# Transformer block: gated linear recurrence, windowed pooling, convolutional gated feed-forward layer

A Trainium2 kernel in Tile, and a series of changes to it. Each change is traced through the code, then its result is given.

TensorE runs each projection's fp32 products as three float32r matmuls on high and low parts that `split` makes with ScalarE and VectorE, accumulating in four two-bank PSUM units of tag `u`. The first phase projects the input while Python generators, paced by `tick` and `pump`, emit the recurrence heads, the pooling groups and the gates. The second phase applies the output projection and the first normalisation, transposes the result with `hidden`, and runs the up-projection as seven block products per pair, interleaved with the generators `prep`, `pair` and `post`. The last phase loads the gated rows back from the DRAM tiles `gd`, accumulates the down-projection over six groups into the `z` tiles and normalises them. Tile orders all of this by its dependencies and slots: three `raw` buffers, five `wh`/`wl` pairs, two `ua`/`uv` pairs, and pools that reuse each other's bytes.

## The inputs

The reference program's inputs, by name, type and shape:

~~~text
x: float32 [1, 1024, 1024]
w_in: float32 [1, 1024, 2560]
pool_w: float32 [1, 4, 128, 128]
pool_scale: float32 [1, 512]
hgrn_lb: float32 [2, 512]
hgrn_gnorm: float32 [1, 128]
w_out: float32 [1, 1024, 1024]
ln1_g: float32 [1, 1024]
ln1_b: float32 [1, 1024]
w_up: float32 [1, 1024, 5632]
conv_w: float32 [1, 3, 5632]
conv_b: float32 [1, 5632]
w_down: float32 [1, 2816, 1024]
ln2_g: float32 [1, 1024]
ln2_b: float32 [1, 1024]
~~~

## The kernel

This version passes the check below.

~~~python
from contextlib import ExitStack
import numpy as np
import concourse.bass as bass
import concourse.tile as tile
from concourse import mybir
from concourse._compat import with_exitstack
F32 = mybir.dt.float32
F32R = mybir.dt.float32r
U8 = mybir.dt.uint8
BF16 = mybir.dt.bfloat16
AF = mybir.ActivationFunctionType
ALU = mybir.AluOpType
AX = mybir.AxisListType
P = 128
T = 1024
D = 1024
KT = D // P
NH = 4
CW = 512
NC = T // P
NL = 7
DFF = 2816
NF = DFF // P
GRP = (2,) + (4,) * 5
ALPHA = 2.0 ** 0.25
LN_EPS = 1e-5
RMS_EPS = 1e-6
PK_LB, PK_PS, PK_CW, PK_CB, PK_IC = 0, 8, 12, 12 + 6 * NF, 12 + 8 * NF
PK_GN = PK_IC + 64
PK_LN = PK_GN + 1
PK_N = PK_LN + 2 * KT
SCRATCH = 1024
SPLIT = 5
SPREAD = (1, 3, 5, 6)
WARM = 16
GAPS = (8, 1.0, 4.5, 4, 7, 3.5, 9)
@with_exitstack
def block_kernel(ctx: ExitStack, tc: tile.TileContext, x, xT, w_ct, w_i, pool_w, w_out, w_up, w_down, pk, rows, masks, ident, out):
    nc = tc.nc
    V, A, G, PE = nc.vector, nc.scalar, nc.gpsimd, nc.tensor
    const = ctx.enter_context(tc.tile_pool(name="const", bufs=1))
    lnp = ctx.enter_context(tc.tile_pool(name="lnp", bufs=1))
    small = ctx.enter_context(tc.tile_pool(name="small", bufs=4))
    rawp = ctx.enter_context(tc.tile_pool(name="rawp", bufs=3))
    big = ctx.enter_context(tc.tile_pool(name="big", bufs=1))
    wp = ctx.enter_context(tc.tile_pool(name="wp", bufs=5))
    ps = ctx.enter_context(tc.tile_pool(name="ps", bufs=4, space=bass.MemoryType.PSUM))
    def unit():
        return ps.tile([P, 1024], F32, tag="u", name="u")
    def raw(src, pieces=1):
        r = rawp.tile([P, 1024], F32, tag="raw", name="raw")
        c = 1024 // pieces
        for i in range(pieces):
            nc.sync.dma_start(out=r[:, i * c:(i + 1) * c], in_=src[:, i * c:(i + 1) * c])
        return r
    def split(r, h, l):
        A.activation(out=h, in_=r, func=AF.Copy)
        V.tensor_tensor(out=l, in0=r, in1=h.bitcast(F32), op=ALU.subtract)
    def wpair():
        return wp.tile([P, 1024], F32R, tag="wh", name="wh"), wp.tile([P, 1024], F32R, tag="wl", name="wl")
    def weight(src, pieces=1):
        r = raw(src, pieces)
        h, l = wpair()
        c = 1024 // pieces
        for i in range(pieces):
            s = slice(i * c, (i + 1) * c)
            split(r[:, s], h[:, s], l[:, s])
        return h, l
    halves, whole = [slice(0, 512), slice(512, 1024)], slice(0, 1024)
    def mm3(o, ah, al, bh, bl, start, stop, **kw):
        PE.matmul(o, lhsT=ah, rhs=bh, start=start, stop=False, **kw)
        PE.matmul(o, lhsT=ah, rhs=bl, start=False, stop=False, **kw)
        PE.matmul(o, lhsT=al, rhs=bh, start=False, stop=stop, **kw)
    clock = [0.0]
    sides = []
    def tick(us):
        clock[0] += us
    def side(gen):
        sides.append([clock[0], gen])
    def pump(drain=False):
        while True:
            due = [s for s in sides if drain or s[0] <= clock[0]]
            if not due:
                return
            s = min(due, key=lambda e: e[0])
            try:
                s[0] = max(s[0], clock[0]) + next(s[1])
            except StopIteration:
                sides.remove(s)
    pkt = const.tile([P, PK_N], F32, name="pkt")
    identt = const.tile([P, P], F32, name="identt")
    onest = const.tile([P, P], F32R, name="onest")
    maskt = const.tile([P, NL, 512], U8, name="maskt")
    lbt = const.tile([P, 2, NH], F32, name="lbt")
    epst = const.tile([P, 2], F32, name="epst")
    bh = big.tile([P, KT, T], F32R, name="bh")
    bl = big.tile([P, KT, T], F32R, name="bl")
    hgp = tc.tile_pool(name="hgp", bufs=1)
    hg = hgp.__enter__()
    sets = [[hg.tile([P, 1024], F32, name=f"hg{i}_{j}") for j in range(5)] for i in range(2)]
    kmt = [lnp.tile([P, 1024], F32, tag=n, name=f"km{n}") for n in "gb"]
    yo = [hg.tile([P, 1024], F32, name=f"yo{j}") for j in range(NH)]
    vt = [hg.tile([P, 2, CW], F32, name=f"vt{j}") for j in range(4)]
    def proj_c(u, w, k, n):
        ns = slice(n * 512, (n + 1) * 512)
        ks = slice(k * P, (k + 1) * P)
        mm3(u[:, ns], w[0][:, ks], w[1][:, ks], bh[:, k, ns], bl[:, k, ns], k == 0, k == KT - 1)
    def proj_tile(w, k_outer=False):
        u = unit()
        kn = [(k, n) for k in range(KT) for n in range(2)] if k_outer else [(k, n) for n in range(2) for k in range(KT)]
        for k, n in kn:
            proj_c(u, w, k, n)
            tick(0.65)
            pump()
        return u
    def proj_i(ws):
        for tp in range(4):
            u = unit()
            for hf in range(2):
                ts = slice((2 * tp + hf) * P, (2 * tp + hf + 1) * P)
                o = u[:, hf * 512:(hf + 1) * 512]
                for k in range(KT):
                    ks = slice((k % 2) * 512, (k % 2 + 1) * 512)
                    wh, wl = ws[k // 2]
                    mm3(o, bh[:, k, ts], bl[:, k, ts], wh[:, ks], wl[:, ks], k == 0, k == KT - 1)
                    tick(0.65)
                    pump()
            A.activation(out=vt[tp], in_=u.rearrange("p (a b) -> p a b", a=2), func=AF.Copy)
            done.add(("v", tp))
    done = set()
    def col(c):
        return c // 2 * P + c % 2 * 512
    def vchunk(c, hs):
        j = c // 2 + c % 2 * 4
        return vt[j // 2][:, j % 2, hs]
    def view(t, off, *dims):
        return bass.AP(tensor=t.tensor, offset=off, ap=[[1024, P], *dims])
    def natural(ap, e):
        v = ap.rearrange("p (q e t) -> p q e t", e=2, t=P)[:, :, e, :]
        return v[:, :, ::-1] if e else v
    def stored(ap, e):
        return ap[:, e * 512:(e + 1) * 512].rearrange("p (q t) -> p q t", t=P)
    sumh, suml = (hg.tile([P, 1024], F32R, name=n) for n in ("sumh", "suml"))
    def sums_split(v):
        while "sum" in done:
            yield 0.5
        done.add("sum")
        split(v, sumh, suml)
    def sums():
        done.remove("sum")
        u = unit()
        for n in range(2):
            PE.matmul(u[:, halves[n]], lhsT=onest, rhs=sumh[:, halves[n]], start=True, stop=False)
            PE.matmul(u[:, halves[n]], lhsT=onest, rhs=suml[:, halves[n]], start=False, stop=True)
        tick(0.9)
        return u
    def hgrn_head(h, uf, uq):
        while h >= 2 and ("o", h - 2) not in done:
            yield 0.5
        F, K, Q, QF, sc = sets[h % 2]
        A.activation(out=F, in_=uf, func=AF.Sigmoid)
        V.tensor_scalar(out=F, in0=F, scalar1=lbt[:, 1, h:h + 1], scalar2=lbt[:, 0, h:h + 1], op0=ALU.mult, op1=ALU.add)
        V.tensor_scalar(out=K, in0=F, scalar1=-1.0, scalar2=1.0, op0=ALU.mult, op1=ALU.add)
        A.activation(out=Q, in_=uq, func=AF.Sigmoid)
        V.tensor_tensor(out=Q, in0=uq, in1=Q, op=ALU.mult)
        V.tensor_tensor(out=QF, in0=Q, in1=F, op=ALU.mult)
        V.tensor_tensor(out=Q, in0=Q, in1=K, op=ALU.mult)
        G.memset(sc, 0.0)
        yield GAPS[0] if h else GAPS[6]
        for lv in range(NL):
            hh = 1 << lv
            nb = 256 // hh
            def first(t, run=1, n=None):
                return view(t, 0, [512 + hh, 2], [2 * hh, nb], [run, n or hh])
            def second(t, run=1, n=None):
                return view(t, hh, [512 - hh, 2], [2 * hh, nb], [run, n or hh])
            km = kmt[h % 2][:, halves[lv % 2]]
            A.activation(out=km.rearrange("p (b o t) -> p o b t", o=2, t=hh), in_=first(K), func=AF.Copy)
            yield GAPS[1]
            ul = unit()
            for p in range(4):
                PE.matmul(ul[:, p * P:(p + 1) * P], lhsT=km[:, p * P:(p + 1) * P],
                          rhs=view(QF, p * P + hh, [2 * hh, 64 // hh], [512 - hh, 2], [1, hh]), start=True, stop=True)
            tick(0.9)
            if lv == 0:
                yield from sums_split(Q)
            if lv == 2:
                ud = sums()
                V.copy_predicated(out=sc.rearrange("p (o c) -> p o c", o=2),
                                  mask=maskt[:, 0:1, :].broadcast_to([P, 2, 512]),
                                  data=ud.rearrange("p (o c) -> p o c", o=2))
            V.tensor_tensor(out=first(K), in0=first(K), in1=second(F, 0), op=ALU.mult)
            V.tensor_tensor(out=second(QF), in0=second(QF), in1=first(F, 0), op=ALU.mult)
            o_t = "p (b o t) -> p o b t"
            V.copy_predicated(out=second(sc), mask=maskt[:, lv, :].rearrange(o_t, o=2, t=hh), data=ul[:, :512].rearrange(o_t, o=2, t=hh))
            V.tensor_tensor(out=view(F, 0, [512, 2], [2 * hh, nb]), in0=first(F, 1, 1).squeeze(3), in1=second(F, 1, 1).squeeze(3), op=ALU.mult)
            yield GAPS[2]
        while ("v", 3) not in done:
            yield 1.0
        hs = slice(h * P, (h + 1) * P)
        ut = unit()
        for c in range(NC - 1):
            PE.transpose(out=ut[:, c * P:(c + 1) * P], in_=K[:, col(c):col(c) + P], identity=identt)
        tick(1.0)
        KTr = Q
        A.activation(out=KTr[:, :7 * P], in_=ut[:, :7 * P], func=AF.Copy)
        yield GAPS[3]
        up = unit()
        for c in range(NC - 1):
            PE.matmul(up[:, c * P:(c + 1) * P], lhsT=KTr[:, c * P:(c + 1) * P], rhs=vchunk(c, hs), start=True, stop=True)
        tick(1.5)
        S = K
        V.tensor_copy(out=S[:, 0:P], in_=up[:, 0:P])
        for c in range(1, NC - 1):
            cs = slice(c * P, (c + 1) * P)
            V.scalar_tensor_tensor(out=S[:, cs], in0=S[:, (c - 1) * P:c * P], scalar=F[:, col(c):col(c) + 1], in1=up[:, cs], op0=ALU.mult, op1=ALU.add)
        yield GAPS[4]
        uo = unit()
        for c in range(NC):
            cs = slice(col(c), col(c) + P)
            PE.matmul(uo[:, cs], lhsT=vchunk(c, hs), rhs=sc[:, cs], start=True, stop=c == 0)
            if c:
                PE.matmul(uo[:, cs], lhsT=S[:, (c - 1) * P:c * P], rhs=QF[:, cs], start=False, stop=True)
        tick(3.3)
        sq = F
        A.activation(out=sq, in_=uo, func=AF.Square)
        yield from sums_split(sq)
        yield GAPS[5]
        us = sums()
        rs = Q
        A.activation(out=rs, in_=us, func=AF.Sqrt, scale=1.0 / P, bias=epst[:, 1:2])
        for i in range(4):
            c = slice(i * 256, (i + 1) * 256)
            V.reciprocal(out=rs[:, c], in_=rs[:, c])
            yield 2.0
        V.scalar_tensor_tensor(out=yo[h], in0=uo, scalar=pkt[:, PK_GN:PK_GN + 1], in1=rs, op0=ALU.mult, op1=ALU.mult)
        done.add(("o", h))
    def gate(h, u, sg):
        while h == 2 and ("p", 0) not in done:
            yield 0.5
        A.activation(out=sg, in_=u, func=AF.Sigmoid)
        V.tensor_tensor(out=sg, in0=u, in1=sg, op=ALU.mult)
        while ("o", h) not in done:
            yield 0.5
        V.tensor_tensor(out=yo[h], in0=yo[h], in1=sg, op=ALU.mult)
        done.add(("g", h))
    def pool_group(g, u, bufs, y, need):
        b0, b1, b2 = bufs
        while need not in done or (("p", g + 1) if g < 3 else ("g", 0)) not in done:
            yield 0.5
        for e in range(2):
            A.activation(out=natural(b0, e), in_=stored(u, e), func=AF.Copy)
        cur = b0
        yield 1.0
        for i in range(g + 1):
            w = 1 << i
            nxt = b1 if i % 2 == 0 else b2
            V.tensor_tensor(out=nxt[:, w:], in0=cur[:, w:], in1=cur[:, :T - w], op=ALU.add)
            G.tensor_copy(out=nxt[:, :w], in_=cur[:, :w])
            cur = nxt
            yield 1.3
        w = 2 << g
        G.tensor_tensor(out=cur[:, :16], in0=cur[:, :16], in1=pkt[:, PK_IC + 16 * g:PK_IC + 16 * (g + 1)], op=ALU.mult)
        G.tensor_tensor(out=cur[:, :16], in0=cur[:, :16], in1=b0[:, :16], op=ALU.subtract)
        V.scalar_tensor_tensor(out=cur[:, 16:], in0=cur[:, 16:], scalar=1.0 / w, in1=b0[:, 16:], op0=ALU.mult, op1=ALU.subtract)
        yield 1.3
        dh, dl = wpair()
        split(cur, dh, dl)
        yield 3.0
        gs = slice(g * P, (g + 1) * P)
        u2 = unit()
        for n in range(2):
            ns = slice(n * 512, (n + 1) * 512)
            mm3(u2[:, ns], pwh[:, gs], pwl[:, gs], dh[:, ns], dl[:, ns], True, True)
        tick(1.3)
        A.activation(out=y, in_=u2, func=AF.Identity, scale=pkt[:, PK_PS + g:PK_PS + g + 1])
        done.add(("p", g))
    warm = const.tile([P, 256], BF16, name="warm")
    V.memset(warm, 0.0)
    uw = unit()
    for i in range(WARM):
        PE.matmul(uw[:, :256], lhsT=warm[:, :P], rhs=warm, start=True, stop=True)
    stage = sets[0] + sets[1][2:]
    first, rest = slice(0, P), slice(P, 1024)
    ws = [wpair() for j in range(3)]
    def load(src, r, h, l, c, q=nc.sync):
        q.dma_start(out=r[:, c], in_=src[:, c])
        split(r[:, c], h[:, c], l[:, c])
    def load_w(j, c, q=nc.sync):
        load(w_ct[j], stage[j], *ws[j], c, q)
    def load_x(k, c):
        load(xT[k], stage[3 + k % 5], bh[:, k, :], bl[:, k, :], c)
    load_w(0, first, nc.scalar)
    load_x(0, halves[0])
    load_x(0, halves[1])
    load_w(1, first)
    load_w(2, first)
    load_w(0, rest)
    load_x(1, whole)
    load_w(1, rest)
    load_w(2, rest)
    us = [unit() for j in range(3)]
    for k in range(KT):
        if k >= 2:
            load_x(k, whole)
        if k == KT - 2:
            nc.sync.dma_start(out=pkt, in_=pk)
        if k == KT - 1:
            wq1 = weight(w_ct[3])
        for u, w in zip(us, ws):
            for n in range(2):
                proj_c(u, w, k, n)
    u0, u1, u2 = us
    mraw = sets[1][0][:, :NL * P]
    nc.sync.dma_start(out=mraw, in_=masks)
    nc.sync.dma_start(out=identt, in_=ident)
    for lv in range(NL):
        G.tensor_copy(out=maskt[:, lv, :].rearrange("p (c t) -> p c t", t=P),
                      in_=mraw[:, lv * P:(lv + 1) * P].rearrange("p (o t) -> p o t", o=1).broadcast_to([P, 4, P]))
    ones = sets[1][1][:, :P]
    G.memset(ones, 1.0)
    A.activation(out=onest, in_=ones, func=AF.Copy)
    V.memset(epst[:, 0:1], -0.5)
    V.memset(epst[:, 1:2], RMS_EPS)
    l3 = pkt[:, PK_LB:PK_LB + 8].rearrange("p (r h) -> p r h", r=2)
    mx = small.tile([P, NH], F32, tag="mx", name="mx", bufs=1)
    ex = small.tile([P, 2, NH], F32, tag="ex", name="ex", bufs=1)
    V.tensor_tensor(out=mx, in0=l3[:, 0, :], in1=l3[:, 1, :], op=ALU.max)
    for r in range(2):
        V.tensor_tensor(out=ex[:, r, :], in0=l3[:, r, :], in1=mx, op=ALU.subtract)
    A.activation(out=ex, in_=ex, func=AF.Exp)
    V.tensor_tensor(out=mx, in0=ex[:, 0, :], in1=ex[:, 1, :], op=ALU.add)
    V.reciprocal(out=mx, in_=mx)
    V.tensor_tensor(out=lbt[:, 0, :], in0=ex[:, 0, :], in1=mx, op=ALU.mult)
    V.tensor_scalar(out=lbt[:, 1, :], in0=lbt[:, 0, :], scalar1=-1.0, scalar2=1.0, op0=ALU.mult, op1=ALU.add)
    side(hgrn_head(0, u0, u1))
    wi = [weight(w_i[j]) for j in range(4)]
    pump()
    uq1 = proj_tile(wq1)
    uf1 = u2
    side(hgrn_head(1, uf1, uq1))
    proj_i(wi)
    pwh, pwl = (hg.tile([P, 512], F32R, name=n) for n in ("pwh", "pwl"))
    rp = rawp.tile([P, 1024], F32, tag="raw", name="rawpw")
    nc.sync.dma_start(out=rp[:, :512], in_=pool_w)
    split(rp[:, :512], pwh, pwl)
    ya = [sets[0][3], sets[0][4], sets[1][3], sets[1][4]]
    tmp = [hg.tile([P, 1024], F32, name=f"tmp{j}") for j in range(2)]
    pb = [tmp[0], sets[0][1], sets[0][2]]
    need = [("o", 2), ("o", 2), ("o", 3), ("o", 3)]
    uf = None
    ahead = [weight(w_ct[4])]
    for j in range(4, 16):
        while len(ahead) < 3 and j + len(ahead) < 16:
            ahead.append(weight(w_ct[j + len(ahead)]))
        w = ahead.pop(0)
        u = proj_tile(w, k_outer=j == 15)
        if j < 8:
            if j % 2 == 0:
                uf = u
            else:
                side(hgrn_head(j // 2, uf, u))
        elif 10 <= j < 14:
            side(pool_group(13 - j, u, pb, ya[j - 10], need[j - 10]))
        else:
            h = j - 8 if j < 10 else j - 12
            side(gate(h, u, tmp[h % 2]))
    pump(drain=True)
    for i, g in enumerate((3, 2, 1, 0)):
        split(ya[i], bh[:, g, :], bl[:, g, :])
    for h in range(NH):
        for e in range(2):
            split(stored(yo[h], e), natural(bh[:, 4 + h, :], e), natural(bl[:, 4 + h, :], e))
    hgp.__exit__(None, None, None)
    zd, hd = [[tc.dram_tile([P, D], F32, name=f"{n}{t}") for t in range(NC)] for n in ("zd", "hd")]
    gd = [tc.dram_tile([P, T], F32, name=f"gd{f}") for f in range(NF)]
    tpp = tc.tile_pool(name="tpp", bufs=1, reuse_waits="tile")
    tp = tpp.__enter__()
    th, tlo = (tp.tile([P, 3, 4, 512], F32R, name=n) for n in ("th", "tlo"))
    zpp = tc.tile_pool(name="zpp", bufs=3, reuse_waits="tile")
    zp = zpp.__enter__()
    z = {}
    def row(i, tag):
        r = lnp.tile([P, D], F32, tag=tag, name=f"row{i}")
        nc.sync.dma_start(out=r, in_=rows[i:i + 1, :].broadcast_to([P, D]))
        return r
    def rstd(mv):
        rs = small.tile([P, 1], F32, tag="rs", name="rs")
        G.tensor_scalar(out=rs, in0=mv[:, 1:2], scalar1=LN_EPS, scalar2=None, op0=ALU.add)
        G.tensor_tensor(out=rs, in0=rs, in1=epst[:, 0:1], op=ALU.pow)
        return rs
    late_shift = []
    def layer_norm(zt, gam, bet, st6, how, sink=None, last=False):
        mv = small.tile([P, 2], F32, tag="mv", name="mv")
        V.bn_aggr(out=mv, in_=st6.rearrange("p a b -> p (a b)"))
        rs = rstd(mv)
        while late_shift:
            late_shift.pop()()
        if how == "spread":
            V.scalar_tensor_tensor(out=zt, in0=zt, scalar=mv[:, 0:1], in1=gam, op0=ALU.subtract, op1=ALU.mult)
            A.activation(out=zt, in_=zt, func=AF.Identity, scale=rs)
            def shift(c):
                G.tensor_tensor(out=zt[:, c], in0=zt[:, c], in1=bet[:, c], op=ALU.add)
                nc.sync.dma_start(out=sink[:, c], in_=zt[:, c])
            if last:
                shift(halves[0])
                late_shift.append(lambda: shift(halves[1]))
            else:
                shift(whole)
            return
        parts = halves if how == "halves" else [slice(0, D)]
        for c in parts:
            V.scalar_tensor_tensor(out=zt[:, c], in0=zt[:, c], scalar=mv[:, 0:1], in1=gam[:, c], op0=ALU.subtract, op1=ALU.mult)
        if how == "halves":
            parts = [halves[0], slice(512, 768), slice(768, 1024)]
        for c in parts:
            V.scalar_tensor_tensor(out=zt[:, c], in0=zt[:, c], scalar=rs, in1=bet[:, c], op0=ALU.mult, op1=ALU.add)
            if sink is not None:
                nc.sync.dma_start(out=sink[:, c], in_=zt[:, c])
    def stats(zt, c, st6):
        V.bn_stats(out=st6[:, c.start // 512, :], in_=zt[:, c])
    w_rows = [None] * KT
    wop = tc.tile_pool(name="wop", bufs=1, side="right", reuse_waits="tile")
    wo_pool = wop.__enter__()
    def out_weight(k):
        if k < 5:
            return weight(w_out[k])
        r = raw(w_out[k])
        h, l = (wo_pool.tile([P, 1024], F32R, name=f"wo{n}{k}") for n in "hl")
        split(r, h, l)
        return h, l
    def out_proj(us, tl, seq=None, at=None):
        for i, (k, ns_) in enumerate(seq or [(k, (0, 1)) for k in range(KT)]):
            if at is not None and i == at[0]:
                at[1]()
            if w_rows[k] is None:
                w_rows[k] = out_weight(k)
            wh, wl = w_rows[k]
            for u, t in zip(us, tl):
                ts = slice(t * P, (t + 1) * P)
                for n in ns_:
                    ns = slice(n * 512, (n + 1) * 512)
                    mm3(u[:, ns], bh[:, k, ts], bl[:, k, ts], wh[:, ns], wl[:, ns], k == 0, k == KT - 1)
    first_half = {}
    def scaled(o, u):
        for k in range(KT):
            ks = slice(k * P, (k + 1) * P)
            A.activation(out=o[:, ks], in_=u[:, ks], func=AF.Identity, scale=pkt[:, PK_LN + k:PK_LN + k + 1],
                         bias=pkt[:, PK_LN + KT + k:PK_LN + KT + k + 1])
    def blocks(ap):
        return ap.rearrange("p (k t) -> p k t", t=P)
    def hidden(t):
        ut = unit()
        for k in range(KT):
            PE.transpose(out=ut[:, k * P:(k + 1) * P], in_=z[t][:, k * P:(k + 1) * P], identity=identt)
        ts = slice(t * P, (t + 1) * P)
        if t < 4:
            r = first_half[t] = zp.tile([P, 1024], F32, tag="fh", name="fh", bufs=2)
            scaled(r, ut)
            split(blocks(r), bh[:, :, ts], bl[:, :, ts])
            return
        r = first_half.pop(t - 4)
        q = lnp.tile([P, 1024], F32, tag="g", name="hq")
        d = lnp.tile([P, 1024], F32, tag="b", name="hd")
        scaled(q, ut)
        lo, hi = halves
        s = slice(ts.start - 512, ts.stop - 512)
        V.tensor_tensor(out=d[:, lo], in0=r[:, lo], in1=q[:, lo], op=ALU.subtract)
        V.scalar_tensor_tensor(out=d[:, hi], in0=q[:, hi], scalar=-1.0, in1=d[:, lo], op0=ALU.mult, op1=ALU.subtract)
        split(blocks(d[:, hi]), th[:, 0, :, s], tlo[:, 0, :, s])
        split(blocks(d[:, lo]), bh[:, 0:4, ts], bl[:, 0:4, ts])
        V.tensor_tensor(out=r[:, lo], in0=q[:, hi], in1=q[:, lo], op=ALU.subtract)
        split(blocks(r[:, lo]), th[:, 1, :, s], tlo[:, 1, :, s])
        V.tensor_tensor(out=r[:, hi], in0=r[:, hi], in1=d[:, hi], op=ALU.add)
        split(blocks(r[:, hi]), th[:, 2, :, s], tlo[:, 2, :, s])
        split(blocks(q[:, hi]), bh[:, 4:8, ts], bl[:, 4:8, ts])
    def z_load(t):
        z[t] = zp.tile([P, D], F32, tag="z", name="z")
        nc.sync.dma_start(out=z[t], in_=x[t])
    def norm1(u, t, parts=(slice(0, 1024),)):
        st6 = small.tile([P, 2, 6], F32, tag="st6", name="st6")
        for p in parts:
            V.scalar_tensor_tensor(out=z[t][:, p], in0=z[t][:, p], scalar=ALPHA, in1=u[:, p], op0=ALU.mult, op1=ALU.add)
            for c in halves:
                if p.start <= c.start < p.stop:
                    stats(z[t], c, st6)
        mv = small.tile([P, 2], F32, tag="mv", name="mv")
        V.bn_aggr(out=mv, in_=st6.rearrange("p a b -> p (a b)"))
        V.tensor_scalar(out=z[t], in0=z[t], scalar1=mv[:, 0:1], scalar2=rstd(mv), op0=ALU.subtract, op1=ALU.mult)
        nc.sync.dma_start(out=zd[t], in_=z[t])
    raws = {}
    def raw_up(i):
        if i not in raws:
            raws[i] = raw(w_up[i])
        return raws[i]
    late = []
    for tl in ((0, 4, 1), (5,), (2,), (3,), (6,)):
        us = [unit() for t in tl]
        for t in tl:
            z_load(t)
        out_proj(us, tl)
        while len(late) > 1:
            hidden(late.pop(0))
        late += tl
        if tl == (6,):
            z_load(7)
            for i in (0, NF, 1):
                raw_up(i)
            raws[NF + 1] = zp.tile([P, D], F32, tag="z", name="z")
            nc.sync.dma_start(out=raws[NF + 1], in_=w_up[NF + 1])
        for u, t in zip(us, tl):
            norm1(u, t)
    hidden(late.pop(0))
    u7 = unit()
    early, rest = range(5), range(5, KT)
    seq = [(k, (n,)) for ks in (early, rest) for n in range(2) for k in ks]
    out_proj([u7], (7,), seq, (10, lambda: hidden(late.pop(0))))
    wop.__exit__(None, None, None)
    uap = tc.tile_pool(name="uap", bufs=2, side="right", reuse_waits="tile")
    ua = uap.__enter__()
    ops, outs = {}, {}
    lo, hi = halves
    def parts(w):
        return [[e[:, c] for e in w] for c in halves]
    def prep(f):
        ra, rv = raw_up(f), raw_up(NF + f)
        w = wpair()
        split(ra, *w)
        o = ops[f] = {}
        o["11"], o["12"] = parts(w)
        yield
        s1 = ua.tile([P, 512], F32, tag="s1", name="s1")
        V.tensor_tensor(out=s1, in0=rv[:, lo], in1=rv[:, hi], op=ALU.add)
        V.tensor_tensor(out=rv[:, lo], in0=ra[:, lo], in1=rv[:, lo], op=ALU.add)
        yield
        V.tensor_tensor(out=ra[:, lo], in0=s1, in1=ra[:, lo], op=ALU.add)
        V.tensor_tensor(out=ra[:, hi], in0=ra[:, lo], in1=ra[:, hi], op=ALU.add)
        yield
        w = wpair()
        split(ra, *w)
        o["s2"], o["s4"] = parts(w)
        yield
        w = wpair()
        split(rv, *w)
        o["s3"], o["22"] = parts(w)
        yield
        o["s1"] = [ua.tile([P, 512], F32R, tag=f"w1{n}", name=f"w1{n}", bufs=1) for n in "hl"]
        split(s1, *o["s1"])
    def prod(o, w, b, start, stop):
        for k in range(4):
            ks = slice(k * P, (k + 1) * P)
            mm3(o, w[0][:, ks], w[1][:, ks], b[0][:, k, :], b[1][:, k, :], start and k == 0, stop and k == 3, skip_group_check=True)
    def block(k, n):
        return [e[:, k * 4:(k + 1) * 4, halves[n]] for e in (bh, bl)]
    B11, T1, B21, B22 = block(0, 0), block(0, 1), block(1, 0), block(1, 1)
    T2, T3, T4 = [[e[:, i] for e in (th, tlo)] for i in range(3)]
    def pair(f):
        w = ops[f]
        a, v = outs[f] = [ua.tile([P, T], F32, tag=f"u{n}", name=f"u{n}") for n in "av"]
        u = unit()
        c1, c2 = u[:, lo], u[:, hi]
        prod(c1, w["11"], B11, True, False)
        A.activation(out=a[:, lo], in_=c1, func=AF.Copy)
        yield
        prod(c2, w["12"], B21, True, True)
        V.tensor_tensor(out=a[:, lo], in0=c2, in1=a[:, lo], op=ALU.add)
        yield
        prod(c1, w["s2"], T2, False, False)
        A.activation(out=a[:, hi], in_=c1, func=AF.Copy)
        yield
        u = unit()
        c3, c4 = u[:, lo], u[:, hi]
        prod(c3, w["s1"], T1, True, False)
        yield
        prod(c1, w["s3"], T3, False, True)
        A.activation(out=v[:, lo], in_=c1, func=AF.Copy)
        V.scalar_tensor_tensor(out=v[:, hi], in0=c3, scalar=-1.0, in1=v[:, lo], op0=ALU.mult, op1=ALU.subtract)
        yield
        prod(c4, w["22"], T4, True, True)
        V.tensor_tensor(out=v[:, lo], in0=c4, in1=v[:, lo], op=ALU.subtract)
        yield
        prod(c3, w["s4"], B22, False, True)
        V.tensor_tensor(out=a[:, hi], in0=c3, in1=a[:, hi], op=ALU.add)
    def conv(c, u, ft):
        cw = PK_CW + 3 * ft
        A.activation(out=c, in_=u, func=AF.Identity, scale=pkt[:, cw + 2:cw + 3], bias=pkt[:, PK_CB + ft:PK_CB + ft + 1])
        for j in (1, 0):
            V.scalar_tensor_tensor(out=c[:, 2 - j:], in0=u[:, :T - 2 + j], scalar=pkt[:, cw + j:cw + j + 1], in1=c[:, 2 - j:], op0=ALU.mult, op1=ALU.add)
    def post(f):
        a, v = outs.pop(f)
        cv, ca = (ug.tile([P, T], F32, tag=f"c{n}", name=f"c{n}") for n in "va")
        conv(cv, v, NF + f)
        yield
        yield
        conv(ca, a, f)
        yield
        A.activation(out=ca, in_=ca, func=AF.Gelu_apprx_tanh)
        yield
        V.tensor_tensor(out=ca, in0=ca, in1=cv, op=ALU.mult)
        nc.sync.dma_start(out=gd[f], in_=ca)
    def step(gens, n=1):
        for i in range(n):
            for g in gens:
                next(g, None)
    preps = [prep(f) for f in range(NF)]
    step([preps[0]])
    step([preps[1]])
    step([preps[0]], 2)
    norm1(u7, 7, halves)
    step([preps[0]], 3)
    pairs = [pair(0), pair(1)]
    step(pairs[:1], 2)
    hidden(7)
    step(pairs[1:], 2)
    norm_rows = [row(0, "g"), row(1, "b")]
    def residual():
        for t in range(NC):
            zr = ug.tile([P, D], F32, tag="zr", name="zr", bufs=1)
            G.dma_start(out=zr, in_=zd[t])
            for r, op in zip(norm_rows, (ALU.mult, ALU.add)):
                G.tensor_tensor(out=zr, in0=zr, in1=r, op=op)
                yield
            G.dma_start(out=hd[t], in_=zr)
    res = residual()
    step([pairs[0], preps[1]], 6)
    zpp.__exit__(None, None, None)
    ugp = tc.tile_pool(name="ugp", bufs=2, reuse_waits="tile")
    ug = ugp.__enter__()
    step([pairs[1], post(0), preps[2]], 6)
    for f in range(2, NF - 1):
        step([res])
        step([pair(f), post(f - 1), preps[f + 1]], 7)
    step([res])
    g2, b2 = row(2, "g"), row(3, "b")
    groups, f0 = [], 0
    for n in GRP:
        groups.append(list(range(f0, f0 + n)))
        f0 += n
    wd = [None] * NF
    def down_weight(f):
        if f % 10 < 5:
            wd[f] = weight(w_down[f])
            return
        r = raw(w_down[f])
        wd[f] = [dn.tile([P, 1024], F32R, tag=f"d{n}", name=f"d{n}") for n in "hl"]
        split(r, *wd[f])
    def gated(f):
        r = raw(gd[f])
        split(r, bh[:, f % 8, :], bl[:, f % 8, :])
    def first_group():
        for f in groups[0]:
            down_weight(f)
            yield
        for i in range(3):
            yield
        for f in groups[0]:
            gated(f)
            yield
    step([pair(NF - 1), first_group()], 7)
    for p in (post(NF - 2), post(NF - 1)):
        step([p], 6)
    ugp.__exit__(None, None, None)
    tpp.__exit__(None, None, None)
    uap.__exit__(None, None, None)
    zq = ctx.enter_context(tc.tile_pool(name="zq", bufs=1, reuse_waits="tile"))
    dn = ctx.enter_context(tc.tile_pool(name="dn", bufs=5, side="right", reuse_waits="tile"))
    z = [zq.tile([P, D], F32, name=f"z{t}") for t in range(NC)]
    for t in range(NC):
        nc.sync.dma_start(out=z[t], in_=hd[t])
    for gi, fs in enumerate(groups):
        last = gi == len(groups) - 1
        ahead = [] if last else list(groups[gi + 1])
        for t in range(NC):
            ts = slice(t * P, (t + 1) * P)
            st6 = small.tile([P, 2, 6], F32, tag="st6", name="st6") if last else None
            us = [unit(), unit()] if last and t >= SPLIT else [unit()] * 2
            def drain(u, c):
                V.tensor_tensor(out=z[t][:, c], in0=u[:, c], in1=z[t][:, c], op=ALU.add)
                stats(z[t], c, st6)
            for u, c in zip(us, halves):
                for f in fs:
                    mm3(u[:, c], bh[:, f % 8, ts], bl[:, f % 8, ts], wd[f][0][:, c], wd[f][1][:, c], f == fs[0], f == fs[-1])
                if last and t >= SPLIT:
                    drain(u, c)
            if not last:
                if gi == 0:
                    V.scalar_tensor_tensor(out=z[t], in0=z[t], scalar=ALPHA, in1=u, op0=ALU.mult, op1=ALU.add)
                else:
                    V.tensor_tensor(out=z[t], in0=u, in1=z[t], op=ALU.add)
                if ahead:
                    f = ahead.pop(0)
                    down_weight(f)
                    gated(f)
                continue
            if t < SPLIT:
                for c in halves:
                    drain(u, c)
            layer_norm(z[t], g2, b2, st6, "spread" if t in SPREAD else "whole" if t < NC - 1 else "halves", out[t * P:(t + 1) * P, :], t == NC - 2)
def _consts():
    s = np.arange(P)
    t = np.arange(P)
    masks = np.concatenate([s[:, None] // (1 << lv) == t[None, :] // (1 << lv) for lv in range(NL)], axis=1).astype(np.float32)
    ic = np.zeros((4, 16), np.float32)
    for g in range(4):
        ic[g] = 1.0 / np.minimum(np.arange(1, 17), 2 << g)
    return np.ascontiguousarray(masks), np.eye(P, dtype=np.float32), np.tile(ic.reshape(1, 64), (P, 1)).astype(np.float32)
def kernel(**inputs):
    import concourse.bacc as _bacc
    import concourse.tile as _tile
    from concourse import mybir as _mybir
    from concourse.bass_utils import run_bass_kernel_spmd as _run
    a = {k: np.asarray(v) for k, v in inputs.items()}
    x = a["x"][0]
    w_in = a["w_in"][0]
    def tiles(w):
        n = w.shape[1] // P
        return w.reshape(KT, P, n, P).transpose(2, 1, 0, 3).reshape(n, P, KT * P)
    wt = tiles(w_in)
    q0, f0 = 4, 8
    order = [f0, q0, f0 + 1, q0 + 1, f0 + 2, q0 + 2, f0 + 3, q0 + 3, 16, 17, 3, 2, 1, 0, 18, 19]
    w_i = w_in[:, 1536:1536 + CW].reshape(4, 2, P, CW).transpose(0, 2, 1, 3).reshape(4, P, 1024)
    chunks = np.arange(T).reshape(NC, P)
    order_t = np.concatenate([chunks[0::2].ravel(), chunks[1::2, ::-1].ravel()])
    masks, ident, ic = _consts()
    lb = a["hgrn_lb"].reshape(2, NH, P).transpose(2, 0, 1).reshape(P, 8)
    psc = a["pool_scale"][0].reshape(4, P).T
    cw = a["conv_w"][0].reshape(3, 2 * NF, P).transpose(2, 1, 0).reshape(P, 6 * NF)
    cb = a["conv_b"][0].reshape(2 * NF, P).T
    ins = {
        "x": x.reshape(NC, P, D),
        "xT": x.T[:, order_t].reshape(KT, P, T),
        "w_ct": wt[order],
        "w_i": w_i,
        "pool_w": a["pool_w"][0].transpose(1, 0, 2).reshape(P, 512),
        "w_out": a["w_out"][0].reshape(KT, P, D),
        "w_up": tiles(a["w_up"][0]),
        "w_down": a["w_down"][0].reshape(NF, P, D),
        "pk": np.concatenate([lb, psc, cw, cb, ic, a["hgrn_gnorm"][0].reshape(P, 1),
                              a["ln1_g"][0].reshape(KT, P).T, a["ln1_b"][0].reshape(KT, P).T], axis=1),
        "rows": np.concatenate([a["ln1_g"], a["ln1_b"], a["ln2_g"], a["ln2_b"]], axis=0),
        "masks": masks,
        "ident": ident,
    }
    nc = _bacc.Bacc("TRN2", target_bir_lowering=False, num_devices=1, dynamic_dma_scratch_size=SCRATCH)
    arrays, args = {}, []
    for name, v in ins.items():
        v = np.ascontiguousarray(v)
        arrays[f"in_{name}"] = v
        args.append(nc.dram_tensor(f"in_{name}", v.shape, _mybir.dt.from_np(v.dtype), kind="ExternalInput").ap())
    args.append(nc.dram_tensor("out_0", (T, D), F32, kind="ExternalOutput").ap())
    with _tile.TileContext(nc) as tc:
        block_kernel(tc, *args)
    r = _run(nc, [arrays], core_ids=[0])
    return r.results[0]["out_0"].reshape(1, T, D)
~~~

## The check

Each version is built for the chip and then run in the instruction-level simulator with its race detector on. The run must end, and the outputs must be finite and agree with the reference within bounds. A version can fail by a data race (a PSUM bank conflict among them), a semaphore race, a deadlock, NaN or inf, wrong values, a read of memory that it has not written, or a refusal by the build. The simulator fills memory that was never written with NaN and refuses most reads of bytes that still belong to an earlier tile. Tile gives a tile its slot at its first write; tiles of one tag take their slots in the order in which the code first writes them, while other ready work may be reordered; a deadlock over slots is found when the kernel is built.

## Change 1, to the kernel above

~~~diff
--- before.py
+++ after.py
@@ -33,6 +33,7 @@
 SPLIT = 5
 SPREAD = (1, 3, 5, 6)
 WARM = 16
+BRIDGE = 2
 GAPS = (8, 1.0, 4.5, 4, 7, 3.5, 9)
 @with_exitstack
 def block_kernel(ctx: ExitStack, tc: tile.TileContext, x, xT, w_ct, w_i, pool_w, w_out, w_up, w_down, pk, rows, masks, ident, out):
@@ -372,7 +373,7 @@
         for e in range(2):
             split(stored(yo[h], e), natural(bh[:, 4 + h, :], e), natural(bl[:, 4 + h, :], e))
     hgp.__exit__(None, None, None)
-    zd, hd = [[tc.dram_tile([P, D], F32, name=f"{n}{t}") for t in range(NC)] for n in ("zd", "hd")]
+    zd = [tc.dram_tile([P, D], F32, name=f"zd{t}") for t in range(NC)]
     gd = [tc.dram_tile([P, T], F32, name=f"gd{f}") for f in range(NF)]
     tpp = tc.tile_pool(name="tpp", bufs=1, reuse_waits="tile")
     tp = tpp.__enter__()
@@ -506,11 +507,13 @@
             z_load(7)
             for i in (0, NF, 1):
                 raw_up(i)
-            raws[NF + 1] = zp.tile([P, D], F32, tag="z", name="z")
-            nc.sync.dma_start(out=raws[NF + 1], in_=w_up[NF + 1])
+            for i in (NF + 1, 2):
+                raws[i] = zp.tile([P, D], F32, tag="z", name="z")
         for u, t in zip(us, tl):
             norm1(u, t)
     hidden(late.pop(0))
+    for i in (NF + 1, 2):
+        nc.sync.dma_start(out=raws[i], in_=w_up[i])
     u7 = unit()
     early, rest = range(5), range(5, KT)
     seq = [(k, (n,)) for ks in (early, rest) for n in range(2) for k in ks]
@@ -556,13 +559,18 @@
     T2, T3, T4 = [[e[:, i] for e in (th, tlo)] for i in range(3)]
     def pair(f):
         w = ops[f]
-        a, v = outs[f] = [ua.tile([P, T], F32, tag=f"u{n}", name=f"u{n}") for n in "av"]
         u = unit()
         c1, c2 = u[:, lo], u[:, hi]
         prod(c1, w["11"], B11, True, False)
+        if f == BRIDGE:
+            yield
+            prod(c2, w["12"], B21, True, True)
+            yield
+        a, v = outs[f] = [ua.tile([P, T], F32, tag=f"u{n}", name=f"u{n}") for n in "av"]
         A.activation(out=a[:, lo], in_=c1, func=AF.Copy)
-        yield
-        prod(c2, w["12"], B21, True, True)
+        if f != BRIDGE:
+            yield
+            prod(c2, w["12"], B21, True, True)
         V.tensor_tensor(out=a[:, lo], in0=c2, in1=a[:, lo], op=ALU.add)
         yield
         prod(c1, w["s2"], T2, False, False)
@@ -603,35 +611,28 @@
             for g in gens:
                 next(g, None)
     preps = [prep(f) for f in range(NF)]
-    step([preps[0]])
-    step([preps[1]])
-    step([preps[0]], 2)
+    step(preps[:2])
     norm1(u7, 7, halves)
-    step([preps[0]], 3)
-    pairs = [pair(0), pair(1)]
+    step(preps[2:3])
+    step(preps[:1], 2)
+    pairs = [pair(f) for f in range(3)]
     step(pairs[:1], 2)
+    step(pairs[1:2])
     hidden(7)
-    step(pairs[1:], 2)
-    norm_rows = [row(0, "g"), row(1, "b")]
-    def residual():
-        for t in range(NC):
-            zr = ug.tile([P, D], F32, tag="zr", name="zr", bufs=1)
-            G.dma_start(out=zr, in_=zd[t])
-            for r, op in zip(norm_rows, (ALU.mult, ALU.add)):
-                G.tensor_tensor(out=zr, in0=zr, in1=r, op=op)
-                yield
-            G.dma_start(out=hd[t], in_=zr)
-    res = residual()
+    step(preps[:1], 3)
+    step(pairs[1:2])
+    step(pairs[2:], 2)
     step([pairs[0], preps[1]], 6)
+    step(preps[2:3])
     zpp.__exit__(None, None, None)
     ugp = tc.tile_pool(name="ugp", bufs=2, reuse_waits="tile")
     ug = ugp.__enter__()
-    step([pairs[1], post(0), preps[2]], 6)
+    p = post(0)
+    step([pairs[1], p, preps[2]], 4)
+    step([pairs[2], pairs[1], p, preps[2]])
+    step([preps[2]])
     for f in range(2, NF - 1):
-        step([res])
-        step([pair(f), post(f - 1), preps[f + 1]], 7)
-    step([res])
-    g2, b2 = row(2, "g"), row(3, "b")
+        step([pairs[2] if f == 2 else pair(f), post(f - 1), preps[f + 1]], 7)
     groups, f0 = [], 0
     for n in GRP:
         groups.append(list(range(f0, f0 + n)))
@@ -665,8 +666,14 @@
     zq = ctx.enter_context(tc.tile_pool(name="zq", bufs=1, reuse_waits="tile"))
     dn = ctx.enter_context(tc.tile_pool(name="dn", bufs=5, side="right", reuse_waits="tile"))
     z = [zq.tile([P, D], F32, name=f"z{t}") for t in range(NC)]
-    for t in range(NC):
-        nc.sync.dma_start(out=z[t], in_=hd[t])
+    g1, b1_ = row(0, "g"), row(1, "b")
+    left = list(range(NC))
+    def residual():
+        t = left.pop(0)
+        zn = zq.tile([P, D], F32, tag="zn", name="zn", bufs=2)
+        nc.sync.dma_start(out=zn, in_=zd[t])
+        V.scalar_tensor_tensor(out=zn, in0=zn, scalar=ALPHA, in1=g1, op0=ALU.mult, op1=ALU.mult)
+        V.tensor_tensor(out=z[t], in0=z[t], in1=zn, op=ALU.add)
     for gi, fs in enumerate(groups):
         last = gi == len(groups) - 1
         ahead = [] if last else list(groups[gi + 1])
@@ -684,13 +691,17 @@
                     drain(u, c)
             if not last:
                 if gi == 0:
-                    V.scalar_tensor_tensor(out=z[t], in0=z[t], scalar=ALPHA, in1=u, op0=ALU.mult, op1=ALU.add)
+                    V.scalar_tensor_tensor(out=z[t], in0=b1_, scalar=ALPHA, in1=u, op0=ALU.mult, op1=ALU.add)
                 else:
                     V.tensor_tensor(out=z[t], in0=u, in1=z[t], op=ALU.add)
                 if ahead:
                     f = ahead.pop(0)
                     down_weight(f)
                     gated(f)
+                elif left and gi:
+                    residual()
+                    if not left:
+                        g2, b2 = row(2, "g"), row(3, "b")
                 continue
             if t < SPLIT:
                 for c in halves:
~~~

This change moves the `ln1` residual from GpSimd and `hd` into the down-projection loop, loads `w_up[2]` into `zp`, and opens `pair(2)` early. Two things are to be checked: whether `raws[2]` stays intact until `preps[2]` last reads it, past `zpp.__exit__`, and whether `pair(2)` gets its `u` units and `ua`/`uv` slots without waiting on work that waits for it.

`raws[2]` is the last tile of tag `z`. Its load follows `hidden(3)`, which frees a slot for `raws[NF + 1]`; `raws[2]` takes the one `hidden(6)` frees inside `out_proj`. `preps[2]` touches it last in its fourth step, `split(ra, *w)`, after `zpp.__exit__`. A release depends on all accessors, and `ugp` has `reuse_waits="tile"`, so `cv` or `ca` lying on those bytes waits. That step needs neither: it writes the eighth `wh`/`wl` pair of the preps, and a slot comes free when `pair(2)` reads `w["12"]` in its second step. The load of `raw_up(NF + 2)` waits for the `raw` slot that the fourth step of `preps[0]` frees; the pair which that step writes follows the one split from `raws[2]`, which needs no `raw` slot.

`ps` has four `u` slots. `pair(0)`, `pair(1)` and `hidden(7)` leave the fourth to `pair(2)`, since `norm1` has drained `u7`; the unit of `hidden(7)` returns after `scaled(q, ut)` for the second unit of `pair(0)`. Both `ua`/`uv` slots belong to pairs 0 and 1, but with `f == BRIDGE` the first two steps only multiply. The third step, which writes `a`, follows four steps of `p`, and `conv(ca, a, f)`, the last reader of `outs[0]`, is in the third of those. `pair(0)` has finished by then, and `p` can wait for the bytes of `raws[2]`, hence for at most the second step of `pair(2)`, so no wait leads back to its third.

Verdict: it passes the check.

Result: the version passed the check.

## Change 2, on top of change 1

~~~diff
--- before.py
+++ after.py
@@ -526,7 +526,7 @@
     def parts(w):
         return [[e[:, c] for e in w] for c in halves]
     def prep(f):
-        ra, rv = raw_up(f), raw_up(NF + f)
+        ra, rv = raw(w_up[f]), raw(w_up[NF + f])
         w = wpair()
         split(ra, *w)
         o = ops[f] = {}
@@ -559,6 +559,7 @@
     T2, T3, T4 = [[e[:, i] for e in (th, tlo)] for i in range(3)]
     def pair(f):
         w = ops[f]
+        a, v = outs[f] = [ua.tile([P, T], F32, tag=f"u{n}", name=f"u{n}") for n in "av"]
         u = unit()
         c1, c2 = u[:, lo], u[:, hi]
         prod(c1, w["11"], B11, True, False)
~~~

This change makes `prep` load both `w_up` tiles with `raw` instead of `raw_up`, and adds an earlier allocation of `a, v` in `pair`. Two things are to be checked: whether the first writes of `raw`, `wh` and `wl` tiles for `preps[0]` to `preps[2]` can proceed in code order without a cycle, and whether the replaced `a, v` tiles take no `ua`/`uv` slot.

`rawp` has three slots, and each `prep` now takes two new `raw` tiles. The tiles loaded earlier by `raw_up` have no reader left, so they return their slots after their loads. The new tiles are first written in code order: `w_up[0]`, `w_up[NF]`, `w_up[1]`, `w_up[NF + 1]`, `w_up[2]`, `w_up[NF + 2]`. The first three fill the pool, and the load of `w_up[NF + 1]` waits.

`w_up[0]` is last read by `split(ra, *w)` in the fourth step of `preps[0]`, `w_up[NF]` in its fifth, and `w_up[1]` in the fourth step of `preps[1]`. These splits write the fourth, fifth and sixth `wh`/`wl` pairs. Two of five pair slots are taken, but pairs too are first written in code order, and the third is split from `w_up[2]` in the first step of `preps[2]`. So `w_up[NF + 1]` waits for a `raw` slot, that slot for the fourth pair, the fourth pair for the third, the third for `w_up[2]`, and `w_up[2]` for `w_up[NF + 1]`.

The earlier `a, v` tiles are rebound before any write, so they take no `ua`/`uv` slot. The circle in `raw` remains.

Verdict: it deadlocks.

Result: the version deadlocked.

~~~text
DeadlockException: Deadlock detected!
Tile raw_2761 (needed by I-2762, InstDMACopy from kernel.py::55) is waiting for a slot of tag 'raw' (without tag= or offset=, a tile's tag is its name) of pool 'rawp' (bufs=3); all of that tag's slots are held by raw_2751, raw_2753, raw_2759.
Tile row2_6447 (needed by I-6448, InstDMACopy from kernel.py::386) is waiting for a slot of tag 'g' of pool 'lnp' (bufs=1); all of that tag's slots are held by row0_5763.
Tile row3_6449 (needed by I-6450, InstDMACopy from kernel.py::386) is waiting for a slot of tag 'b' of pool 'lnp' (bufs=1); all of that tag's slots are held by row1_5765.
If the tiles on a line above must be live at the same time, raise bufs= for their tag or give some of them another tag.
  line 763, in kernel: with _tile.TileContext(nc) as tc:
~~~

## Change 3, on top of change 1

~~~diff
--- before.py
+++ after.py
@@ -627,10 +627,9 @@
     zpp.__exit__(None, None, None)
     ugp = tc.tile_pool(name="ugp", bufs=2, reuse_waits="tile")
     ug = ugp.__enter__()
-    p = post(0)
-    step([pairs[1], p, preps[2]], 4)
-    step([pairs[2], pairs[1], p, preps[2]])
-    step([preps[2]])
+    step([pairs[1], post(0), preps[2]], 4)
+    step(pairs[2:])
+    step([pairs[1], preps[2]], 3)
     for f in range(2, NF - 1):
         step([pairs[2] if f == 2 else pair(f), post(f - 1), preps[f + 1]], 7)
     groups, f0 = [], 0
~~~

This change steps `post(0)` inside one four-step call with `pairs[1]` and `preps[2]`, then steps `pairs[2]` once and the other two three more times. Two things are to be checked: whether `pairs[2]` can first write its `a, v` tiles once `post(0)` has finished reading `outs[0]`, and whether `post(0)` is stepped far enough to store `gd[0]` before `gated(0)` loads it.

`ua` and `uv` have two slots each, held by `pair(0)` and `pair(1)`. `post(0)` reads `v` in its first step and `a` in its third, with `conv(ca, a, f)`; its second step emits nothing. The four-round call covers both reads, and `pair(0)` finished in the six-round call before it. `step(pairs[2:])` is the third step of `pair(2)`, the first that writes `a`, so it finds a slot released by work that does not depend on it.

`post` holds four `yield` lines, so five steps are needed to reach its end. Step four emits the `AF.Gelu_apprx_tanh` activation; only step five emits `V.tensor_tensor(out=ca, in0=ca, in1=cv, op=ALU.mult)` and `nc.sync.dma_start(out=gd[f], in_=ca)`. Here `post(0)` is built inside the list, gets exactly four steps and is referenced nowhere afterwards. The later calls run `post(1)` to `post(NF - 1)`, so `gd[0]` alone has no writer.

In its sixth step `first_group` calls `gated(0)`, whose `raw(gd[f])` loads all 128 × 1024 elements of that unwritten tile. The simulator has filled them with NaN, and `split` would carry them into `bh[:, 0, :]`, an operand of the first group's sums for every `z[t]`.

Verdict: it produces NaN or inf.

Result: the version produced NaN or inf.

~~~text
NonfiniteError: gd0_1992 has 131072 nan elements, 100%
~~~
